# A change to a kernel

A Trainium2 kernel in Tile for eight cores. Each change is traced through the code before it is run; then its result is given, and at the end why.

## The inputs

From the reference program:

~~~python
D_MODEL = 1024
BATCH = 1
SEQ = 256
DEPTH = 1
CHUNK = 64
Q_BLOCK = 128
A_HEADS = 8
A_HEAD_DIM = 64
A_WIDTH = A_HEADS * A_HEAD_DIM
IDX_HEADS = 8
IDX_DIM = 64
IDX_TOPK_MAX = 256
B_HEADS = 4
B_QK_DIM = 64
B_V_DIM = 128
B_QK_WIDTH = B_HEADS * B_QK_DIM
B_WIDTH = B_HEADS * B_V_DIM
MIX_WIDTH = A_WIDTH + B_WIDTH
IN_WIDTH = 3 * A_WIDTH + IDX_HEADS * IDX_DIM + IDX_DIM + IDX_HEADS + 2 * B_QK_WIDTH + 2 * B_WIDTH
REL_BUCKETS = 32
REL_MAX_DIST = 128
N_EXPERTS = 32
TOP_K = 4
D_FF = 1024
SWIGLU_LIMIT = 7.0
SWIGLU_ALPHA = 1.702
ROPE_BASE = 10000.0
RMS_EPS = 1e-5
LN_EPS = 1e-6
kernel_name = "hybrid_dsa_retention_moe_block"
_drawn_inputs = setup_float32
def setup_float32(seed: int = 0) -> dict:
    key = jax.random.key(0)
    ks = jax.random.split(key, 16)
    f32 = jnp.float32
    def nrm(k, shape, scale):
        return jax.random.normal(k, shape, f32) * scale
    return {
        "x": nrm(ks[0], (BATCH, SEQ, D_MODEL), 1.0),
        "norm1_gain": 1.0 + nrm(ks[1], (DEPTH, D_MODEL), 0.02),
        "w_in": nrm(ks[2], (DEPTH, D_MODEL, IN_WIDTH), D_MODEL ** -0.5),
        "rel_bias": nrm(ks[3], (REL_BUCKETS, A_HEADS), 0.5),
        "idx_k_ln_gain": 1.0 + nrm(ks[4], (DEPTH, IDX_DIM), 0.02),
        "idx_k_ln_bias": nrm(ks[5], (DEPTH, IDX_DIM), 0.02),
        "ret_gn_gain": 1.0 + nrm(ks[6], (DEPTH, B_WIDTH), 0.02),
        "w_out": nrm(ks[7], (DEPTH, MIX_WIDTH, D_MODEL), MIX_WIDTH ** -0.5),
        "norm2_gain": 1.0 + nrm(ks[8], (DEPTH, D_MODEL), 0.02),
        "w_router": nrm(ks[9], (DEPTH, D_MODEL, N_EXPERTS), D_MODEL ** -0.5),
        "b_router": nrm(ks[10], (DEPTH, N_EXPERTS), 0.01),
        "w_mlp1": nrm(ks[11], (DEPTH, N_EXPERTS, D_MODEL, 2 * D_FF), D_MODEL ** -0.5),
        "b_mlp1": nrm(ks[12], (DEPTH, N_EXPERTS, 2 * D_FF), 0.01),
        "w_mlp2": nrm(ks[13], (DEPTH, N_EXPERTS, D_FF, D_MODEL), D_FF ** -0.5),
        "b_mlp2": nrm(ks[14], (DEPTH, N_EXPERTS, D_MODEL), 0.01),
        "final_gain": 1.0 + nrm(ks[15], (D_MODEL,), 0.02),
    }
def setup_float32(seed=0):
    import zlib
    import numpy as np
    out = dict(_drawn_inputs(seed))
    spreads = {}
    factors = {'b_mlp1': 8.0, 'b_mlp2': 8.0, 'final_gain': 2.863}
    for name, (base, spread) in spreads.items():
        noise = np.random.default_rng([zlib.crc32(name.encode()), seed]).standard_normal(out[name].shape)
        drawn = base * np.exp(spread * noise) if base else spread * noise
        out[name] = jnp.asarray(drawn.astype(out[name].dtype))
    for name, factor in factors.items():
        out[name] = (out[name] * factor).astype(out[name].dtype)
    return out
def setup_inputs():
    return {k: jnp.asarray(v).astype(jnp.bfloat16) for k, v in setup_float32(0).items()}
~~~

## The kernel

This version passes the check below. Parts that the changes do not touch are left out, as marked.

~~~python
from contextlib import ExitStack
import numpy as np
from concourse import mybir
import concourse.bass as bass
F16 = mybir.dt.float16
F32 = mybir.dt.float32
I32 = mybir.dt.int32
BF = mybir.dt.bfloat16
AF = mybir.ActivationFunctionType
OP = mybir.AluOpType
AX = mybir.AxisListType
CORES = ("core_a", "core_b", "hbm")
WINDOW = 1024
CAP = 64
GROUPS = [list(range(8))]
SYNC = mybir.DependencyInfo(mybir.DependencyClass.Sync, mybir.DependencyReason.DATA)
def input_shard_spec():
    return {
        "rel_bias": (None, CORES),
        "ret_gn_gain": (None, CORES),
        "w_out": (None, None, CORES),
        "w_router": (None, CORES, None),
        "w_mlp1": (None, CORES, None, None),
        "b_mlp1": (None, CORES, None),
        "w_mlp2": (None, CORES, None, None),
        "b_mlp2": (None, CORES, None),
    }
def _bucket(rel):
    n = abs(rel)
    b = 16 if rel > 0 else 0
    if n < 8:
        return b + n
    for i, lim in enumerate((12, 16, 23, 32, 46, 64, 91)):
        if n < lim:
            return b + 8 + i
    return b + 15
def _tables():
    inv = (1.0 / (np.float32(10000.0) ** np.linspace(0.0, 1.0, 32, dtype=np.float32))).astype(np.float32)
    ang = np.arange(256, dtype=np.float32)[:, None] * inv[None, :]
    cos = np.cos(ang).T
    sin = np.sin(ang).T
    rope = np.zeros((64, 256 + 256 + 64), np.float16)
    rope[:, 0:256] = np.concatenate([cos, cos], 0)
    rope[:, 256:512] = np.concatenate([sin, sin], 0)
    for i in range(32):
        rope[i + 32, 512 + i] = -1.0
        rope[i, 512 + i + 32] = 1.0
    lg = np.log(1.0 - 2.0 ** (-5.0 - np.arange(4)))
    dec = np.stack([lg.astype(np.float16), (lg - lg.astype(np.float16)).astype(np.float16)], 1).reshape(4, 2, 1)
    hot = np.zeros((32, 384), np.float16)
    for j in range(383):
        hot[_bucket(j - 255), j] = 1.0
    sel = np.zeros((4, 4, 64), np.float16)
    for e in range(4):
        sel[e, e] = 1.0
    return rope, dec, hot, sel.reshape(4, 256)
def kernel(tc, ins, outs):
    nc = tc.nc
    V, S, G, PE = nc.vector, nc.scalar, nc.gpsimd, nc.tensor
    pid = nc.partition_id()
    pid_loads = {}
    for i in nc.cur_bb.bb.instructions:
        pid_loads[i.engine] = i
    NOSYNC = mybir.DependencyInfo(mybir.DependencyClass.NoSync, mybir.DependencyReason.DATA)
    def behind(ins, first):
        tc.add_manual_dep(ins, first.name, NOSYNC, reason="issue order")
        return ins
    rope_c, dec_c, hot_c, sel_c = _tables()
    rope_d = nc.inline_tensor(rope_c, name="rope_c")
    dec_d = nc.inline_tensor(dec_c, name="dec_c")
    hot_d = nc.inline_tensor(hot_c, name="hot_c")
    sel_d = nc.inline_tensor(sel_c, name="sel_c")
    w_in = ins["w_in"][0].rearrange("(p k) n -> p k n", p=128)
    x = ins["x"][0]
    def ev(i, out, in_, scale=None):
        if i % 2 == 0:
            if scale is None:
                V.tensor_copy(out, in_)
            else:
                V.tensor_scalar(out, in_, scale, None, OP.mult)
        else:
            if scale is None:
                S.activation(out, in_, AF.Copy)
            else:
                S.activation(out, in_, AF.Copy, scale=scale)
    with (
        tc.tile_pool(name="big", bufs=1) as big,
        tc.tile_pool(name="keep", bufs=1) as keep,
        tc.tile_pool(name="dr", bufs=1, space=bass.MemoryType.DRAM) as dr,
        ExitStack() as early_pools,
    ):
        ch = early_pools.enter_context(tc.tile_pool(name="ch", bufs=1))
        R0, R3 = 0, 32768 * 3 + 32768
        off = [R3]
        def early(shape, dt, name):
            n = int(np.prod(shape[1:])) * mybir.dt.size(dt)
            t = big.tile(shape, dt, name=name, offset=off[0])
            off[0] += (n + 31) // 32 * 32
            assert off[0] <= R3 + 32768, name
            return t
        xt = early([128, 2, 1024], BF, "xt")
# ... lines 102 to 106 left out
        ht = early([128, 2, 1024], F16, "ht")
        kw = early([16, 8, 72], BF, "kw")
        assert off[0] <= R3 + 22528
        off[0] = R3 + 22528
        recvp = early([128, 8, 128], F16, "recvp")
        mixall = early([128, 8, 256], F16, "mixall")
        qiT = early([64, 8, 192], F16, "qiT")
        stream = []
        def load(dst, src, size):
            i = nc.sync.dma_start(out=dst, in_=src)
            stream.append((i, size))
            tot = size
            for j in range(len(stream) - 2, -1, -1):
                tot += stream[j][1]
                if tot > WINDOW + (256 if len(stream) < 12 else 0):
                    tc.add_manual_dep(i.ins, stream[j][0].ins.name, SYNC, reason="stream window")
                    break
        behind(S.preload_act_table_set("natural_log_exp_and_others").ins, pid_loads[mybir.EngineType.Activation])
        for t in range(2):
            nc.sync.dma_start(out=xt[:, t, :], in_=x.rearrange("(p t) d -> p t d", t=2)[:, t, :])
        S.dma_start(out=kw[:], in_=ins["w_in"][0].rearrange("(r a k) n -> r a k n", a=16, k=8)[bass.ds(pid, 1), :, :, 2048:2120].rearrange("r a k n -> (r a) k n"))
        i = S.dma_start(out=widx[:], in_=w_in[:, :, bass.ds(1536 + pid * 64, 64)])
        stream.append((i, 240))
        wo = ch.tile([128, 8, 128], BF, name="wo")
        load(wo[:], ins["w_out"][0].rearrange("(p b) d -> p b d", b=8), 256)
        w1, w2 = {}, {}
        def weights(e, o):
            t = big.tile([128, 8, 2048], BF, name=f"w1_{e}", offset=o)
            return [t[:, :, 512 * n:512 * n + 512] for n in range(4)]
        w1[0] = weights(0, 0)
        load(w1[0][0][:, 0:2, :], ins["w_mlp1"][0, 0].rearrange("(k p) f -> p k f", p=128)[:, 0:2, 0:512], 256)
        g1 = ch.tile([128, 8], BF, name="g1")
        nc.sync.dma_start(out=g1[:], in_=ins["norm1_gain"][0].rearrange("(p k) -> p k", k=8))
        kind, odd, high = pid // 2, pid % 2, pid // 4
        last = (kind + 1) // 4
        o = kind * 512 + odd * 256 + last * 1608
        for k in range(0, 8, 4):
            load(wpr[:, k:k + 4, 0:256], w_in[:, k:k + 4, bass.ds(o, 256)], 256)
        for j in range(2):
            o = 2120 + 256 * kind - 192 * last + (128 + 64 * j) - 128 * odd + 64 * j * high + 128 * (high * (1 - odd))
            load(wpr[:, :, 256 + 64 * j:320 + 64 * j], w_in[:, :, bass.ds(o, 64)], 240)
        cst = keep.tile([128, 448], F16, name="cst")
        ident, flip, tri, iota = (cst[:, 0:128], cst[:, 128:256], cst[:, 256:384], cst[:, 384:448])
        one = keep.tile([128, 128], F16, name="one")
        behind(G.memset(one[:], 1.0).ins, pid_loads[mybir.EngineType.Pool])
        G.affine_select(ident, one[:], [[1, 128]], OP.is_equal, 0.0, base=0, channel_multiplier=-1)
        G.affine_select(flip, one[:], [[1, 128]], OP.is_equal, 0.0, base=-127, channel_multiplier=1)
        G.affine_select(tri, one[:], [[1, 128]], OP.is_ge, 0.0, base=0, channel_multiplier=-1)
        G.iota(iota, [[1, 64]], base=1, channel_multiplier=0, allow_small_or_imprecise_dtypes=True)
        hot = ch.tile([32, 384], F16, name="hot")
        G.dma_start(out=hot[:], in_=hot_d[:, :])
        rb = ch.tile([32, 1], BF, name="rb")
        G.dma_start(out=rb[:], in_=ins["rel_bias"][:, :])
        rope = ch.tile([128, 576], F16, name="rope")
        G.dma_start(out=rope[64:128, :], in_=rope_d[:, :])
        dec = ch.tile([128, 256], F16, name="dec")
        row = ch.tile([2, 33], F16, name="row")
        G.dma_start(out=row[:, 32:33], in_=dec_d[bass.ds(pid // 2, 1)].rearrange("o p n -> p (o n)"))
        dist = ch.tile([128, 256], F16, name="dist")
        G.iota(dist[:], [[1, 256]], base=0, channel_multiplier=-1, allow_small_or_imprecise_dtypes=True)
        for e, o in ((1, 32768), (2, 98304)):
            w1[e] = weights(e, o)
        for e, o in ((0, 65536), (1, 65536 + 16384), (2, 0), (3, 16384)):
            w2[e] = None
        def wsrc(name, e):
            return ins[name][0, e].rearrange("(k p) f -> p k f", p=128)
        def load_rows(dst, src, width, per, first=0):
            for k in range(first, 8, per):
                load(dst[:, k:k + per, :], src[:, k:k + per, :], per * width // 4)
        for e in range(2):
            for n in range(4):
                load_rows(w1[e][n], wsrc("w_mlp1", e)[:, :, 512 * n:512 * n + 512], 512, 2, 2 if e + n == 0 else 0)
        for e, o in ((0, 65536), (1, 65536 + 16384)):
            w2[e] = big.tile([128, 8, 1024], BF, name=f"w2_{e}", offset=o)
            load_rows(w2[e], wsrc("w_mlp2", e), 1024, 1)
        pin = tc.keep_in_program_order
        pkf = keep.tile([128, 2, 81], F32, name="pk")
        bb = keep.tile([128, 2, 2, 1024], BF, name="bb")
        pkall = keep.tile([128, 8, 162], F32, name="pkall")
        pk = pkf[:].bitcast(F16)
        with (
            tc.tile_pool(name="ps", bufs=8, space=bass.MemoryType.PSUM) as ps,
            tc.collective(replica_groups=GROUPS, shared_outs=[recvp[:], qiT[:], mixall[:], pkall[:], wkw[:]], sems=5) as cc,
        ):
            sem_q, sem_m, sem_p, sem_a, sem_w = cc.sems
            def bank(shape, dt, name):
                return ps.tile(shape, dt, name=name, tag="b")
            identb = ch.tile([128, 128], BF, name="identb")
            behind(V.tensor_copy(identb[:], ident).ins, pid_loads[mybir.EngineType.DVE])
            ep = ch.tile([128, 3], F32, name="ep")
            V.memset(ep[:, 2:3], 1.0)
            V.memset(ep[:, 0:1], 1e-5)
            V.memset(ep[:, 1:2], 1e-6)
            inc = cc.remote_dma_broadcast_einops(wkw[:].rearrange("p k n -> p (k n)"), kw[:].rearrange("a k n -> a (k n)"), remote_sem=sem_w, repeat="R a f -> S (R a) f")
            cc.wait_inc(sem_w, inc, acquire=[wkw[:]])
            prm = ch.tile([2, 128], BF, name="prm")
            G.dma_start(out=prm[0:1, :], in_=bass.AP(ins["idx_k_ln_gain"][:].tensor, 0, [[64, 1], [0, 2], [1, 64]]))
            G.dma_start(out=prm[1:2, :], in_=bass.AP(ins["idx_k_ln_bias"][:].tensor, 0, [[64, 1], [0, 2], [1, 64]]))
            xs = ch.tile([128, 2, 128], BF, name="xs")
            G.tensor_copy(xs[:], xt[:, :, bass.ds(pid * 128, 128)])
            wr = ch.tile([128, 32], BF, name="wr")
            G.dma_start(out=wr[:], in_=ins["w_router"][0])
            br = keep.tile([128, 33], F32, name="br")
            brow = ch.tile([1, 32], BF, name="brow")
            G.dma_start(out=brow[:], in_=ins["b_router"][:, :])
            b1 = keep.tile([4, 2048], BF, name="b1")
            G.dma_start(out=b1[:], in_=ins["b_mlp1"][0])
            sel = keep.tile([4, 256], F16, name="sel")
            G.dma_start(out=sel[:], in_=sel_d[:, :])
            gn1f = ch.tile([128, 8], F32, name="gn1f")
            lngf = ch.tile([128, 2], F32, name="lngf")
            prmf2 = keep.tile([128, 10], F32, name="prmf2")
            gn2f, gn2of = prmf2[:, 0:8], prmf2[:, 8:9]
            def warm(n, pool, after=None, **kw):
                if after is not None:
                    with tc.issue_after(after.ins):
                        warm(n, pool, **kw)
                    return
                pw = pool.tile([128, 512], F32, name="pw", **kw)
                for i in range(n):
                    PE.matmul(pw[:, 0:448], ident, cst[:], start=True, stop=True)
            warm(9, ps, tag="b")
            ss = ch.tile([128, 2], F32, name="ss")
            rs = ch.tile([128, 2], F32, name="rs")
            S.activation(ht[:, 0, :], xt[:, 0, :], AF.Square, accum_out=ss[:, 0:1])
            pin(V.scalar_tensor_tensor(ht[:, 1, :], xt[:, 1, :], 1.0, xt[:, 1, :], OP.mult, OP.mult, accum_out=ss[:, 1:2]))
            S.activation(rs[:], ss[:], AF.Ln, scale=1.0 / 1024, bias=ep[:, 0:1])
            S.activation(rs[:], rs[:], AF.Exp, scale=-0.5)
            for t in range(2):
                nrm = V.tensor_scalar(ht[:, t, :], xt[:, t, :], rs[:, t:t + 1], None, OP.mult)
            with tc.issue_after(nrm.ins):
                V.tensor_copy(gn1f[:], g1[:])
            for k2 in range(4):
                tp = bank([128, 2, 256], F16, "tp")
                for k in range(2):
                    for t in range(2):
                        kk = 2 * k2 + k
                        PE.transpose(tp[:, k, 128 * t:128 * t + 128], ht[:, t, kk::8], ident)
                for k in range(2):
                    kk = 2 * k2 + k
                    ev(kk, hT[:, kk, :].rearrange("c (p t) -> c t p", t=2), tp[:, k, :].rearrange("c (t p) -> c t p", t=2), gn1f[:, kk:kk + 1])
            qim = ch.tile([64, 192], F16, name="qim")
            kin = ch.tile([128, 2, 64], F16, name="kin")
            kiT = ch.tile([64, 256], F16, name="kiT")
            wi = ch.tile([128, 2, 8], F16, name="wi")
            kst = ch.tile([128, 2, 6], F32, name="kst")
            kmv = ch.tile([128, 2, 2], F32, name="kmv")
            krs = ch.tile([128, 2], F32, name="krs")
            pq = bank([64, 192], F32, "pq")
            for k in range(8):
                PE.matmul(pq[:], widx[:, k, :], hT[:, k, 64:256], start=k == 0, stop=k == 7)
            V.tensor_copy(qim[:], pq[:])
            inc = cc.remote_dma_broadcast_einops(qiT[:], qim[:], remote_sem=sem_q, repeat="R p f -> S p R f")
            cc.wait_inc(sem_q, inc, acquire=[qiT[:]])
            pki = bank([128, 2, 72], F32, "pki")
            for t in range(2):
                for k in range(8):
                    lk = PE.matmul(pki[:, t, :], hT[:, k, 128 * t:128 * t + 128], wkw[:, k, :], start=k == 0, stop=k == 7)
            V.tensor_copy(wi[:], pki[:, :, 64:72])
            for t in range(2):
                V.bn_stats(kst[:, t, :], pki[:, t, 0:64])
                V.bn_aggr(kmv[:, t, :], kst[:, t, :])
            S.activation(krs[:], kmv[:, :, 1], AF.Ln, bias=ep[:, 1:2])
            kex = S.activation(krs[:], krs[:], AF.Exp, scale=-0.5)
            for t in range(2):
                V.tensor_scalar(kin[:, t, :], pki[:, t, 0:64], kmv[:, t, 0:1], krs[:, t:t + 1], OP.subtract, OP.mult)
            dwA = ch.tile([128, 8, 128], F16, name="dwA")
            dwB = big.tile([128, 8, 64], F16, name="dwB", offset=R3 + 2048)
            G.tensor_tensor(dwB[64:128], cst[64:128, 64:128].unsqueeze(1).to_broadcast([64, 8, 64]), wi[64:128, 0, :].unsqueeze(2).to_broadcast([64, 8, 64]), OP.mult)
            G.tensor_tensor(dwA[:], ident.unsqueeze(1).to_broadcast([128, 8, 128]), wi[:, 1, :].unsqueeze(2).to_broadcast([128, 8, 128]), OP.mult)
            pu = bank([1, 384], F32, "pu")
            rbh = ch.tile([32, 1], F16, name="rbh")
            with tc.issue_after(nrm.ins):
                V.tensor_copy(rbh[:], rb[:])
            pprm = bank([128, 2], BF, "pprm")
            with tc.issue_after(lk.ins):
                pin(PE.transpose(pprm[:], prm[:], identb[0:2, 0:2]))
            with tc.issue_after(kex.ins):
                V.tensor_copy(lngf[:], pprm[:])
            pin(PE.matmul(pu[:], rbh[:], hot[:], start=True, stop=True))
            us = ch.tile([1, 384], F16, name="us")
            S.activation(us[:], pu[:], AF.Copy)
            ud = dr.tile([1, 384], F16, name="ud")
            G.dma_start(out=ud[:], in_=us[:])
            tf = ch.tile([128, 256], F16, name="tf")
            uda = ud[:]
            G.dma_start(out=tf[:], in_=bass.AP(uda.tensor, uda.offset, [[1, 128], [1, 256]]))
            prm2 = ch.tile([10, 128], BF, name="prm2")
            G.memset(prm2[:], 1.0)
            G.dma_start(out=prm2[9:10, 64:128], in_=ins["ret_gn_gain"][:, :])
            G.dma_start(out=prm2[0:8, :], in_=ins["norm2_gain"][0].rearrange("(k p) -> k p", p=128))
            G.dma_start(out=prm2[8:9, :], in_=ins["norm2_gain"][0].rearrange("(k p) -> k p", p=128)[bass.ds(pid, 1), :])
            b2 = keep.tile([4, 1024], BF, name="b2")
            G.dma_start(out=b2[:], in_=ins["b_mlp2"][0])
            PIECES = ((0, 512), (512, 256), (768, 256))
            selq = keep.tile([4, 128], F16, name="selq")
            G.affine_select(selq[:].rearrange("p (a b) -> p a b", b=4), one[0:4].rearrange("p (a b) -> p a b", b=4), [[0, 32], [1, 4]], OP.is_equal, 0.0, base=0, channel_multiplier=-1)
            fgq = keep.tile([4, 256], BF, name="fgq")
            gf = keep.tile([128, 256], F32, name="gf")
            fgt = ins["final_gain"][:].tensor
            for (c0, w) in PIECES:
                G.dma_start(out=fgq[:, c0 // 4:(c0 + w) // 4], in_=bass.AP(fgt, c0, [[w // 4, 4], [1, w // 4]]))
            prj = [bank([128, 384], F32, "prj") for _ in range(2)]
            sp = big.tile([128, 8, 2, 64], F16, name="sp", offset=R3 + 4096)
            def project(t, ks):
                for k in ks:
                    pin(PE.matmul(prj[t][:], hT[:, k, 128 * t:128 * t + 128], wpr[:, k, :], start=k == 0, stop=k == 7))
            project(0, range(8))
            project(1, range(2))
            tk = bank([64, 256], F16, "tk")
            for t in range(2):
                pin(PE.transpose(tk[:, 128 * t:128 * t + 128], kin[:, t, :], ident))
            project(1, range(2, 8))
            for t in range(2):
                mine4 = sp[:, bass.ds(odd * 4, 4), t, :]
                other4 = sp[:, bass.ds(4 - odd * 4, 4), t, :].rearrange("p (j d) c -> p j d c", d=2)
                own = prj[t][:, 0:256].rearrange("p (i c) -> p i c", c=64)
                two = prj[t][:, 256:384].rearrange("p (j c) -> p j c", c=64).unsqueeze(2).to_broadcast([128, 2, 2, 64])
                if t == 0:
                    behind(S.activation(mine4, own, AF.Copy).ins, kex.ins)
                    S.activation(other4, two, AF.Copy)
                else:
                    V.tensor_copy(mine4, own)
                    V.tensor_copy(other4, two)
            inc_a = cc.remote_dma_broadcast_einops(recvp[:], sp[:].rearrange("p s t c -> p s (t c)"), remote_sem=sem_a, rearrange="R p S f -> S p R f")
            S.activation(kiT[:], tk[:], AF.Identity, scale=lngf[0:64, 0:1], bias=lngf[0:64, 1:2])
            rA = big.tile([128, 8, 256], F16, name="rA", offset=oht)
            rB = big.tile([128, 8, 128], F16, name="rB", offset=R3)
            for g2 in range(2):
                pd = bank([128, 4, 128], F32, "pdb")
                for j in range(4):
                    PE.matmul(pd[64:128, j, :], qiT[:, 4 * g2 + j, 0:64], kiT[:, 0:128], start=True, stop=True)
                if g2:
                    V.tensor_scalar(rB[64:128, 4 * g2:4 * g2 + 4, :], pd[64:128], 0.0, None, OP.max)
                else:
                    S.activation(rB[64:128, 4 * g2:4 * g2 + 4, :], pd[64:128], AF.Relu)
            for g2 in range(4):
                pd = bank([128, 2, 256], F32, "pd")
                for j in range(2):
                    PE.matmul(pd[:, j, :], qiT[:, 2 * g2 + j, 64:192], kiT[:], start=True, stop=True)
# ... lines 347 to 349 left out
                else:
                    S.activation(dst, pd[:], AF.Relu)
            sB = bank([128, 128], F32, "sB")
            sA = bank([128, 256], F32, "sA")
            for h in range(8):
                PE.matmul(sB[64:128, :], dwB[64:128, h, :], rB[64:128, h, :], start=h == 0, stop=h == 7)
            for h in range(8):
                PE.matmul(sA[:], dwA[:, h, :], rA[:, h, :], start=h == 0, stop=h == 7)
            WA = ch.tile([128, 256], F32, name="WA")
            WB = ch.tile([128, 128], F32, name="WB")
            G.memset(WB[0:64, 0:64], -3e38)
            G.memset(WB[0:64, 64:128], -1e30)
            G.memset(WA[0:64, 192:256], -1e30)
            S.activation(WB[64:128, :], sB[64:128, :], AF.Copy)
            S.activation(WA[:, 0:192], sA[:, 0:192], AF.Copy)
            wal = S.activation(WA[64:128, 192:256], sA[64:128, 192:256], AF.Copy)
            pbr = bank([128, 33], F32, "pbr")
            pin(PE.matmul(pbr[:, 0:32], one[0:1, :], brow[:], start=True, stop=True))
            pin(PE.matmul(pbr[:, 32:33], one[0:2, :], row[:, 32:33], start=True, stop=True))
            behind(S.activation(br[:], pbr[:], AF.Copy).ins, wal.ins)
            bx = behind(S.activation(dec[:], dist[:], AF.Exp, scale=br[:, 32:33]).ins, wal.ins)
            G.affine_select(dec[:], dec[:], [[1, 256]], OP.is_ge, 0.0, base=0, channel_multiplier=-1)
            for i in range(8):
                pb = bank([128, 512], F32, "pb")
                pin(PE.matmul(pb[:], sel[:, 128 * (i // 4):128 * (i // 4) + 128], b1[:, 512 * (i % 4):512 * (i % 4) + 512], start=True, stop=True))
                behind(S.activation(bb[:, i // 4, :, 256 * (i % 4):256 * (i % 4) + 256], pb[:].rearrange("p (f two) -> p two f", two=2), AF.Copy).ins, bx)
            cc.wait_inc(sem_a, inc_a, acquire=[recvp[:]])
            stat = big.tile([128, 4, 2, 2, 64], F16, name="stat", offset=R3 + 6272)
# ... lines 378 to 380 left out
            qkT = ch.tile([128, 2, 256], F16, name="qkT")
            for m in range(2):
                pq = bank([128, 256], F16, "pqk")
                for t in range(2):
                    PE.transpose(pq[:, 128 * t:128 * t + 128], stat[:, m, t].rearrange("p o c -> p (o c)"), ident)
                S.activation(qkT[:, m, :], pq[:], AF.Copy, scale=0.125 if m == 0 else 1.0)
            t1 = ch.tile([128, 512], F16, name="t1")
            G.tensor_tensor(t1[64:128, :].rearrange("p (a b) -> p a b", a=2), qkT[64:128], rope[64:128, 0:256].unsqueeze(1).to_broadcast([64, 2, 256]), OP.mult)
            prt = bank([128, 512], F32, "prt")
            PE.matmul(prt[64:128, :], rope[64:128, 512:576], qkT[64:128].rearrange("p a b -> p (a b)"), start=True, stop=True)
            rq = ch.tile([128, 2, 256], F16, name="rq")
            t2 = big.tile([128, 512], F16, name="t2", offset=R3 + 3072)
            V.tensor_tensor(t2[64:128, :].rearrange("p (a b) -> p a b", a=2), prt[64:128, :].rearrange("p (a b) -> p a b", a=2), rope[64:128, 256:512].unsqueeze(1).to_broadcast([64, 2, 256]), OP.mult)
            V.tensor_tensor(rq[64:128].rearrange("p a b -> p (a b)"), t1[64:128, :], t2[64:128, :], OP.add)
            gg = ch.tile([128, 2, 64], F32, name="gg")
            sg = ch.tile([128, 2, 64], F32, name="sg")
# ... lines 397 to 402 left out
            m8 = ch.tile([128, 16, 8], F32, name="m8")
            lg = ch.tile([128, 384], F32, name="lg")
            ex = ch.tile([128, 384], F16, name="ex")
            mx = ch.tile([128, 2], F32, name="mx")
            sm = ch.tile([128, 2], F32, name="sm")
            pl = bank([128, 384], F32, "pl")
            def probs(t, W, a, b):
                V.tensor_scalar(lg[:, a:b], W[:], -1e35, 1e30, OP.is_lt, OP.mult)
                V.scalar_tensor_tensor(lg[:, a:b], lg[:, a:b], -1e30, pl[:, a:b], OP.add, OP.add)
                V.tensor_reduce(mx[:, t:t + 1], lg[:, a:b], AX.X, OP.max, negate=True)
                S.activation(ex[:, a:b], lg[:, a:b], AF.Exp, bias=mx[:, t:t + 1], accum_out=sm[:, t:t + 1])
            for it in range(8):
                V.max(m8[64:128, 8 + it, :], WB[64:128, :])
                V.match_replace(WB[64:128, :], m8[64:128, 8 + it, :], WB[64:128, :], -3e38)
            pin(PE.matmul(pl[:, 0:128], qkT[0:64, 0, 0:128], qkT[0:64, 1, 0:128], start=True, stop=False))
            pin(PE.matmul(pl[:, 0:128], flip, tf[:, 128:256], start=False, stop=True))
            pin(PE.matmul(pl[:, 128:384], qkT[0:64, 0, 128:256], qkT[0:64, 1, :], start=True, stop=False))
            pin(PE.matmul(pl[:, 128:384], flip, tf[:], start=False, stop=True))
            mt = ch.tile([128, 2, 128], F16, name="mt")
            pst = bank([128, 384], F32, "pst")
            PE.matmul(pst[:, 0:256], rq[64:128, 1, 0:128], rq[64:128, 0, :], start=True, stop=True)
            PE.matmul(pst[:, 256:384], rq[64:128, 1, 128:256], rq[64:128, 0, 128:256], start=True, stop=True)
            sT = ch.tile([128, 384], F16, name="sT")
            V.tensor_tensor(sT[:, 0:256], pst[:, 0:256], dec[:], OP.mult)
            V.tensor_tensor(sT[:, 256:384], pst[:, 256:384], dec[:, 0:128], OP.mult)
            py = bank([128, 2, 128], F32, "py")
            PE.matmul(py[:, 0, :], sT[:, 0:128], stat[:, 2:4, 0, 1, :], start=True, stop=True)
            PE.matmul(py[:, 1, :], sT[:, 128:256], stat[:, 2:4, 0, 1, :], start=True, stop=False)
# ... lines 431 to 434 left out
            yst = ch.tile([128, 2, 6], F32, name="yst")
            ymv = ch.tile([128, 2, 2], F32, name="ymv")
            yrs = ch.tile([128, 2], F32, name="yrs")
            yn = ch.tile([128, 2, 64], F32, name="yn")
# ... lines 439 to 446 left out
            probs(0, WB, 0, 128)
            pe_ = bank([128, 3, 128], F16, "peT")
            eT = ch.tile([128, 3, 128], F16, name="eT")
            po = bank([128, 2, 64], F32, "po")
            PE.transpose(pe_[:, 0, :], ex[:, 0:128], ident)
            S.activation(eT[:, 0, :], pe_[:, 0, :], AF.Copy)
            PE.matmul(po[:, 0, :], eT[:, 0, :], stat[:, 2, 0, 0, :], start=True, stop=True)
            pprm2 = bank([128, 10], BF, "pprm2")
            PE.transpose(pprm2[:], prm2[:], identb[0:10, 0:10])
            S.activation(prmf2[:], pprm2[:], AF.Copy)
            wrg = ch.tile([128, 32], F16, name="wrg")
            G.tensor_scalar(wrg[:], wr[:], gn2of, None, OP.mult)
# ... lines 459 to 469 left out
            for t in range(2):
                V.tensor_scalar(mt[:, t, 0:64], po[:, t, :], sm[:, t:t + 1], None, OP.mult)
            pm = bank([128, 256], F16, "pm")
            for t in range(2):
                mm = PE.transpose(pm[:, 128 * t:128 * t + 128], mt[:, t, :], ident)
            mine = ch.tile([128, 256], F16, name="mine")
# ... lines 476 to 480 left out
            warm(9, ps, after=mm, tag="b")
            px = bank([128, 2, 128], F32, "px")
            pxT = bank([128, 256], F32, "pxT")
            for t in range(2):
                for r in range(8):
# ... lines 486 to 490 left out
            x1T = ch.tile([128, 256], F16, name="x1T")
            S.activation(x1T[:], pxT[:], AF.Copy)
            plg = bank([128, 2, 32], F32, "plg")
            for t in range(2):
                PE.matmul(plg[:, t, :], x1T[:, 128 * t:128 * t + 128], wrg[:], start=True, stop=True)
            V.tensor_tensor(pk[:, :, 0:128], px[:], xs[:], OP.add)
            sq = ch.tile([128, 128], F32, name="sq")
# ... lines 498 to 505 left out
        for n in range(4):
            w1[3].append(big.tile([128, 8, 512], BF, name=f"w1_3_{n}", offset=R3 + 8192 * n)[:])
            for e in (2, 3):
                load_rows(w1[e][n], wsrc("w_mlp1", e)[:, :, 512 * n:512 * n + 512], 512, 2)
        with (
            tc.tile_pool(name="mo", bufs=1) as mo,
            tc.tile_pool(name="pz", bufs=1, space=bass.MemoryType.PSUM) as pz,
        ):
            po = [[pz.tile([128, 512], F32, name=f"po{t}{hf}", tag=f"po{t}{hf}") for hf in range(2)] for t in range(2)]
            id8 = mo.tile([128, 128], F16, name="id8")
# ... lines 516 to 521 left out
            red = mo.tile([128, 2, 33], F32, name="red")
            V.tensor_reduce(red[:, :, 0:32], pv4[:, :, :, 128:160].rearrange("p r t c -> p t c r"), AX.X, OP.add)
            V.tensor_reduce(red[:, :, 32], pvf[:, :, 80, :], AX.X, OP.add)
            ep2 = mo.tile([128, 1], F32, name="ep2")
            V.memset(ep2[:], 1e-5)
            rs2 = mo.tile([128, 2], F32, name="rs2")
            S.activation(rs2[:], red[:, :, 32], AF.Ln, scale=1.0 / 1024, bias=ep2[:])
            S.activation(rs2[:], rs2[:], AF.Exp, scale=-0.5)
            lo = mo.tile([128, 2, 32], F32, name="lo")
            for t in range(2):
                V.scalar_tensor_tensor(lo[:, t, :], red[:, t, 0:32], rs2[:, t:t + 1], br[:, 0:32], OP.mult, OP.add)
            t8 = mo.tile([128, 2, 8], F32, name="t8")
            for t in range(2):
                V.max(t8[:, t, :], lo[:, t, :])
            msk = mo.tile([128, 2, 32], F32, name="msk")
            V.tensor_tensor(msk[:], lo[:], t8[:, :, 3:4].to_broadcast([128, 2, 32]), OP.is_ge)
            mown = mo.tile([128, 2, 4], F16, name="mown")
            V.tensor_copy(mown[:], msk[:, :, bass.ds(pid * 4, 4)])
            ppos = pz.tile([128, 2, 4], F32, name="ppos", tag="t")
# ... lines 541 to 544 left out
            pos = mo.tile([128, 2, 4], F32, name="pos")
            V.tensor_tensor(pos[:], ppos[:], mown[:], OP.mult)
            cnt = mo.tile([128, 1], F32, name="cnt")
            V.tensor_reduce(cnt[:], ppos[:, 1, :], AX.X, OP.max)
            cnti = mo.tile([128, 1], I32, name="cnti")
            V.tensor_copy(cnti[:], cnt[:])
            P = mo.tile([128, 2, 4, 64], F16, name="P")
# ... lines 552 to 554 left out
            ET = mybir.EngineType
            QS = [ET.PE, ET.DVE, ET.Activation, ET.Pool, ET.SP]
# ... lines 557 to 559 left out
            hg = mo.tile([128, 8, 256], F16, name="hg")
            for r2 in range(4):
                ph = pz.tile([128, 2, 256], F32, name="ph", tag=("z", "z", "y", "t")[r2], bufs=2 if r2 < 2 else 1)
# ... lines 563 to 571 left out
            ex4 = mo.tile([128, 2, 32], F32, name="ex4")
            nm = mo.tile([128, 2], F32, name="nm")
            V.tensor_scalar(nm[:], t8[:, :, 0], -1.0, None, OP.mult)
            gs = mo.tile([128, 2], F32, name="gs")
# ... lines 576 to 581 left out
            cmb = mo.tile([128, 2, 4], F32, name="cmb")
            for t in range(2):
                V.tensor_scalar(cmb[:, t, :], ex4[:, t, bass.ds(pid * 4, 4)], gs[:, t:t + 1], None, OP.mult)
            cmh = mo.tile([128, 2, 4], F16, name="cmh")
            V.tensor_copy(cmh[:], cmb[:])
            Pg = mo.tile([128, 2, 4, 64], F16, name="Pg")
# ... lines 588 to 590 left out
            pgT = mo.tile([128, 2, 2, 128], F16, name="pgT")
            pg = pz.tile([128, 2, 2, 128], F16, name="pg", tag="t")
# ... lines 593 to 596 left out
            cT = mo.tile([4, 2, 128], F16, name="cT")
            pc = pz.tile([4, 2, 128], F16, name="pc", tag="y")
# ... lines 599 to 602 left out
            def swiglu(z, dst, tmp=None, bias=None):
                zz = z[:].rearrange("p (f two) -> p f two", two=2)
                gl, ln, sg2 = tmp or [mo.tile([128, 256], F16, name=q, tag=q, bufs=2) for q in ("gl", "ln", "sg2")]
# ... lines 606 to 615 left out
            pgf = pz.tile([128, 256], F32, name="pgf", tag="t")
            PE.matmul(pgf[:], selq[:], fgq[:], start=True, stop=True)
            V.tensor_copy(gf[:], pgf[:])
            pa = pz.tile([128, 2, 2, 128], F16, name="pa", tag="t")
            acts = []
            def up(pr, between=None, before_turn=None):
                es = (2 * pr, 2 * pr + 1)
                act = mo.tile([128, 1024], F16, name="act", tag="act", bufs=2)
                aT = mo.tile([128, 8, 128], F16, name="aT", tag="aT", bufs=2)
                def turn(n):
                    for j in range(2):
                        PE.transpose(pa[:, n % 2, j, :], act[:, 256 * n + 128 * j:256 * n + 128 * j + 128], ident)
                    ev(n, aT[:, 2 * n:2 * n + 2, :], pa[:, n % 2])
                for n in range(4):
                    z = pz.tile([128, 512], F32, name="z", tag="z", bufs=2)
# ... lines 631 to 642 left out
                if before_turn:
                    before_turn(aT)
                    for j in range(2):
                        pin(PE.transpose(pa[:, 1, j, :], act[:, 768 + 128 * j:896 + 128 * j], ident))
                    V.tensor_copy(aT[:, 6:8, :], pa[:, 1])
                else:
# ... lines 649 to 652 left out
            for e, o in ((2, 0), (3, 16384)):
                w2[e] = big.tile([128, 8, 1024], BF, name=f"w2_{e}", offset=o)
            parts = [(n, e, k, k + st) for n, st in ((0, 2), (1, 4)) for e in (2, 3) for k in range(0, 8, st)]
            for n, e, k0, k1 in parts + [(2, 2, 0, 4), (2, 3, 0, 4), (2, 2, 4, 8), (2, 3, 4, 6), (2, 3, 6, 8)]:
                c0, w = PIECES[n]
                load(w2[e][:, k0:k1, c0:c0 + w], wsrc("w_mlp2", e)[:, k0:k1, c0:c0 + w], (k1 - k0) * w // 4)
            def down(y, aT, pr, c0, w, js=range(8), pin=lambda i: i, es=(0, 1)):
                for j in js:
                    for i in es:
                        pin(PE.matmul(y[64 * i:64 * i + 64, 0:w], aT[:, j, 64 * i:64 * i + 64], w2[2 * pr + i][:, j, c0:c0 + w], start=j == 0, stop=j == 7))
            yb0 = mo.tile([128, 1024], F16, name="yb0")
            def first(hf):
                y = pz.tile([128, 512], F32, name="y", tag="y")
                down(y, aT0, 0, 512 * hf, 512)
                ev(hf, yb0[:, 512 * hf:512 * hf + 512], y[:])
            def head(aT):
                y0.append(pz.tile([128, 512], F32, name="y", tag="y"))
                down(y0[0], aT, 1, 0, 512, range(6), pin)
            y0 = []
            def between(n):
                if n == 0:
                    first(1)
                elif n == 1:
                    for t in range(2):
                        for hf in range(2):
                            o = po[t][hf][:]
                            PE.matmul(o, cT[:, t, :], b2[:, 512 * hf:512 * hf + 512], start=False, stop=True, skip_group_check=True)
                            PE.matmul(o, pgT[:, 0, t, :], yb0[:, 512 * hf:512 * hf + 512], start=False, stop=True, skip_group_check=True)
# ... lines 681 to 683 left out
            with fits.Else():
                o = 32768 + 8704
                st = big.tile([128, 8, 512], BF, name="st", offset=o)
                hTa = big.tile([128, 8, 256], F16, name="hTa", offset=o + 8192)
                acf = big.tile([128, 2, 1024], F16, name="acf", offset=o + 12288)
                aTf = big.tile([128, 8, 256], F16, name="aTf", offset=o + 16384)
                zs = big.tile([128, 512], F32, name="zs", offset=o + 20480)
                zf = [pz.tile([128, 512], F32, name="zf", tag="z", bufs=2) for _ in range(2)]
                tmp = [big.tile([128, 256], F16, name=f"tmp{i}", offset=o + 22528 + 512 * i) for i in range(3)]
                dg = mo.tile([128, 2, 128], F16, name="dg")
                for t in range(2):
                    V.tensor_scalar(dg[:, t, :], ident, rs2[:, t:t + 1], None, OP.mult)
                ov = mo.tile([128, 2, 4], F32, name="ov")
# ... lines 697 to 703 left out
                ove = mo.tile([128, 2], F32, name="ove")
                selx = mo.tile([4, 128], F16, name="selx")
                with tc.For_i(0, 4, 1) as e:
                    V.tensor_copy(ove[:].unsqueeze(2), ov[:, :, bass.ds(e, 1)])
                    for i in range(2):
                        V.tensor_copy(selx[:, 64 * i:64 * i + 64], sel[:, bass.ds(64 * e, 64)])
# ... lines 710 to 731 left out
            tc.add_manual_dep(pre.ins, last[0].ins.name, mybir.DependencyInfo(mybir.DependencyClass.NoSync, mybir.DependencyReason.DATA), reason="table after the last sigmoid")
            yp, recv, fall = [], [], []
            off2 = 32768
            def late(shape, dt, name):
                nonlocal off2
                t = big.tile(shape, dt, name=name, offset=off2)
                off2 += (int(np.prod(shape[1:])) * mybir.dt.size(dt) + 31) // 32 * 32
                return t
            for n, (c0, w) in enumerate(PIECES):
# ... lines 741 to 748 left out
            fo = [mo.tile([128, 128], F16, name="fo0"), mo.tile([128, 64], F16, name="fo1"), mo.tile([128, 35], F32, name="fo2")]
            fj = mo.tile([128, 128], F16, name="fj")
            held = mo.tile([1, 1], BF, name="held")
            spr = late([128, 2, 256], F16, "spr")
            sh = {"q": 4, "t": 2}
            with tc.collective(replica_groups=GROUPS, shared_outs=[r[:] for r in recv] + [f[:] for f in fall], sems=6) as cc:
                sems = cc.sems
                incs = {}
                def out_of(n):
                    c0, w = PIECES[n]
                    if n:
                        S.activation(yb[:, c0:c0 + w], ys[n][:, 0:w], AF.Copy)
                    else:
                        V.tensor_copy(yb[:, c0:c0 + w], ys[n][:, 0:w])
                def scatter(n):
                    c0, w = PIECES[n]
                    for t in range(2):
                        o = po[t][c0 // 512][:, c0 % 512:c0 % 512 + w]
                        pin(PE.matmul(o, pgT[:, 1, t, :], yb[:, c0:c0 + w], start=False, stop=True, skip_group_check=True))
                        ev(t, yp[n][:, t, :], o)
                def send(n):
                    incs[n] = cc.remote_dma_broadcast_einops(recv[n][:], yp[n][:], remote_sem=sems[n], rearrange="R (S a) t (q c) -> S (a t q) R c", sizes={"q": 4})
                def reduce(n):
# ... lines 772 to 774 left out
                    if n == 2:
                        pd = pz.tile([128, w // 4], F32, name="pf2d", tag="z", bufs=2)
                        for r in range(8):
                            pin(PE.matmul(pd[:], ident, recv[n][:, r, :], start=r == 0, stop=r == 7))
                    pf = pz.tile([128, w // 4], F32, name=f"pf{n}", tag="tyz"[n], bufs=2 if n == 2 else 1)
                    for r in range(8):
                        pin(PE.matmul(pf[:], ident, recv[n][:, r, :], start=r == 0, stop=r == 7))
                    if n == 2:
                        V.tensor_tensor(fo[2][:].bitcast(F16)[:, 0:64], pf[:], gf[:, sl], OP.mult)
# ... lines 784 to 787 left out
                def share(n):
                    if n < 2:
                        incs[3 + n] = cc.remote_dma_broadcast_einops(fall[n][:], fo[n][:], remote_sem=sems[3 + n], repeat="R (a t q) c -> S (R a) t (q c)", sizes=sh)
                    else:
                        incs[5] = cc.remote_dma_broadcast_einops(fall[2][:], fo[2][:], remote_sem=sems[5], repeat="R (a t q) c -> S (R a) t q c", sizes=sh)
                hold = G.tensor_copy(held[:], w2[3][0:1, 3, 1023:1024])
                ys = y0 + [pz.tile([128, 512], F32, name="y", tag="z", bufs=2) for _ in range(2)]
                down(ys[0], aT1, 1, 0, 512, (6, 7), pin)
                out_of(0)
                psp = pz.tile([128, 2, 256], F32, name="psp", tag="t")
                for j in range(2):
                    pin(PE.matmul(psp[:, j, :], acts[1][64:128, 768 + 128 * j:896 + 128 * j], pgT[64:128, 1].rearrange("p t c -> p (t c)"), start=True, stop=True))
                S.activation(spr[:], psp[:], AF.Copy)
                for i in range(2):
                    down(ys[1], aT1, 1, 512, 256, range(8), pin, (i,))
                    if i == 0:
                        scatter(0)
                out_of(1)
                def tail(i, j):
                    pin(PE.matmul(ys[2][64 * i:64 * i + 64, 0:256], aT1[:, j, 64 * i:64 * i + 64], w2[2 + i][:, j, 768:1024], start=j == 0, stop=j == (7, 5)[i]))
                for i in range(2):
                    for j in range(4):
# ... lines 810 to 817 left out
                for j in range(2):
                    for t in range(2):
                        pin(PE.matmul(po[t][1][:, 256:512], spr[:, j, 128 * t:128 * t + 128], w2[3][:, 6 + j, 768:1024], start=False, stop=True, skip_group_check=True))
                scatter(2)
                send(2)
# ... lines 823 to 829 left out
                fs = mo.tile([128, 2], F32, name="fs")
                fr = mo.tile([128, 2], F32, name="fr")
# ... lines 832 to 834 left out
                for t in range(2):
                    S.activation(ob[:, t, 512:768], fall[1][:, t, :], AF.Copy, scale=fr[:, t:t + 1])
                for t in range(2):
                    V.tensor_scalar(ob[:, t, 0:512], fall[0][:, t, :], fr[:, t:t + 1], None, OP.mult)
# ... lines 839 to 846 left out
~~~

## The check

Each version is built for the chip and then run in the instruction-level simulator with its race detector on. The run must end, and the outputs must be finite and agree with the reference within bounds. A version can fail by a data race, a semaphore race, a deadlock, NaN or inf, wrong values, a read of memory that it has not written, or a refusal by the build. The simulator fills memory that was never written with NaN and refuses most reads of bytes that still belong to an earlier tile. Tile gives a tile its slot at its first write; tiles of one tag take their slots in the order in which the code first writes them, while other ready work may be reordered; a deadlock over slots is found when the kernel is built.

## Change 1, to the kernel above

~~~diff
--- before.py
+++ after.py
@@ -39,12 +39,7 @@
     ang = np.arange(256, dtype=np.float32)[:, None] * inv[None, :]
     cos = np.cos(ang).T
     sin = np.sin(ang).T
-    rope = np.zeros((64, 256 + 256 + 64), np.float16)
-    rope[:, 0:256] = np.concatenate([cos, cos], 0)
-    rope[:, 256:512] = np.concatenate([sin, sin], 0)
-    for i in range(32):
-        rope[i + 32, 512 + i] = -1.0
-        rope[i, 512 + i + 32] = 1.0
+    rope = np.concatenate([cos, sin], 1).astype(np.float16)
     lg = np.log(1.0 - 2.0 ** (-5.0 - np.arange(4)))
     dec = np.stack([lg.astype(np.float16), (lg - lg.astype(np.float16)).astype(np.float16)], 1).reshape(4, 2, 1)
     hot = np.zeros((32, 384), np.float16)
@@ -158,7 +153,7 @@
         rb = ch.tile([32, 1], BF, name="rb")
         G.dma_start(out=rb[:], in_=ins["rel_bias"][:, :])
         rope = ch.tile([128, 576], F16, name="rope")
-        G.dma_start(out=rope[64:128, :], in_=rope_d[:, :])
+        G.dma_start(out=rope[0:32, 0:512], in_=rope_d[:, :])
         dec = ch.tile([128, 256], F16, name="dec")
         row = ch.tile([2, 33], F16, name="row")
         G.dma_start(out=row[:, 32:33], in_=dec_d[bass.ds(pid // 2, 1)].rearrange("o p n -> p (o n)"))
@@ -274,6 +269,9 @@
             dwB = big.tile([128, 8, 64], F16, name="dwB", offset=R3 + 2048)
             G.tensor_tensor(dwB[64:128], cst[64:128, 64:128].unsqueeze(1).to_broadcast([64, 8, 64]), wi[64:128, 0, :].unsqueeze(2).to_broadcast([64, 8, 64]), OP.mult)
             G.tensor_tensor(dwA[:], ident.unsqueeze(1).to_broadcast([128, 8, 128]), wi[:, 1, :].unsqueeze(2).to_broadcast([128, 8, 128]), OP.mult)
+            G.memset(rope[64:128, 512:576], 0.0)
+            G.tensor_copy(rope[64:96, 544:576], cst[64:96, 64:96])
+            G.tensor_scalar(rope[96:128, 512:544], cst[96:128, 96:128], -1.0, None, OP.mult)
             pu = bank([1, 384], F32, "pu")
             rbh = ch.tile([32, 1], F16, name="rbh")
             with tc.issue_after(nrm.ins):
@@ -286,6 +284,9 @@
             pin(PE.matmul(pu[:], rbh[:], hot[:], start=True, stop=True))
             us = ch.tile([1, 384], F16, name="us")
             S.activation(us[:], pu[:], AF.Copy)
+            prc = bank([128, 512], F32, "prc")
+            pin(PE.matmul(prc[64:128, :], cst[0:32, 0:32].unsqueeze(1).to_broadcast([32, 2, 32]), rope[0:32, 0:512], start=True, stop=True))
+            behind(S.activation(rope[64:128, 0:512], prc[64:128, :], AF.Copy).ins, kex.ins)
             ud = dr.tile([1, 384], F16, name="ud")
             G.dma_start(out=ud[:], in_=us[:])
             tf = ch.tile([128, 256], F16, name="tf")
~~~

### Trace

1. The hunks in order.
   - `_tables`: `rope` goes from a [64, 576] table (cos twice, sin twice, rotation matrix) to [32, 512], fp16.
   - Load: the Pool DMA now fills `rope[0:32, 0:512]` instead of `rope[64:128, :]`. The SBUF tile keeps its [128, 576] shape.
   - After `dwA`: three Pool instructions write `rope[64:128, 512:576]`, the last two reading `cst`.
   - After `us`: a new PSUM tile `prc` [128, 512] F32 with tag "b", one pinned matmul into partitions 64 to 127, and one ScalarE copy into `rope[64:128, 0:512]`, ordered behind `kex`.

2. Table shape. `ang` is [256, 32], so `cos` and `sin` are each [32, 256] after `.T`, and joining on axis 1 gives [32, 512]. `dst` is `rope[0:32, 0:512]`, also [32, 512], and both are fp16, so no cast enters the DMA. The old assignment into an fp16 array rounded the same float32 values, so the table's numbers are unchanged.

3. Readers of `rope` in print besides the new matmul: `t1` reads `rope[64:128, 0:256]`, `prt` takes `rope[64:128, 512:576]`, and `t2` reads `rope[64:128, 256:512]`. All sit on partitions 64 to 127. The new writers must cover 64 x 576 elements: the ScalarE copy covers columns 0 to 511 and the Pool memset covers columns 512 to 575. No byte read is left unwritten.

4. Is the rotation matrix the same? Formerly row `i + 32`, column `512 + i` held -1, and row `i`, column `544 + i` held +1; the load put row r on partition 64 + r.
   - For i = 0: -1 at partition 96, column 512; +1 at partition 64, column 544.
   - New: `rope[64:96, 544:576]` takes `cst[64:96, 64:96]`, whose ones are at (64 + i, 64 + i), so they land at column 544 + i.
   - `rope[96:128, 512:544]` takes the block at 96 times -1, so -1 lands at (96 + i, 512 + i).
   - For i = 31: +1 at (95, 575), -1 at (127, 543), both as before.
   The remaining two 32 x 32 blocks stay 0 from the memset. The product leaves -0.0 off the diagonal, which adds nothing to a finite sum.

5. Could the copies overtake the memset, or read `cst` too early? `ident` is `cst[:, 0:128]`, written by an `affine_select` on Pool. The Trainium skill's GPSIMD page warns that consecutive Pool instructions are no barrier between Q7 cores. Here each core's 16 partitions are the same for the memset, the copy and the read of `cst` (source and destination both start at 64, or both at 96), so no core needs another core's bytes. Tile also records the write-after-write and read-after-write pairs. All operands are SBUF, which Pool may access. The order holds.

6. The matmul by hand. `lhsT` is `cst[0:32, 0:32].unsqueeze(1).to_broadcast([32, 2, 32])`: K = 32, with 2 x 32 = 64 columns. Column m = 32r + i is the unit vector at i.
   - Output row m is therefore table row i: m = 0 gives row 0, m = 31 row 31, m = 32 row 0, m = 63 row 31.
   - On partitions 64 to 127 that reproduces `[cos, cos]` in columns 0 to 255 and `[sin, sin]` in 256 to 511.
   Each sum has one nonzero term, an fp16 value times 1.0, so fp32 PSUM holds it exactly and the copy back to fp16 returns the same bits.

7. Legality of that matmul. Both inputs start at partition 0 and both are fp16. The output starts at 64 and is 64 wide, like `pd[64:128, j, :]`. N = 512 fp32 is 2 KiB, exactly one bank. `start=True` clears bits only in that bank's upper two quadrants, where no other group lives. The stationary operand has a zero-step middle dimension; the SBUF page says the partition comes from dim 0 and later dims are element steps along the partition, so steps 0 and 1 are encodable. With 64 columns the 128-weight fast load and its column-step limit do not apply. Whether the builder flattens a three-dim `lhsT` by its free size is not printed; the three-dim `rhs` `stat[:, 2:4, 0, 1, :]` against a two-dim output shows free dims being flattened for the moving side only. This remains a small build risk.

8. Who writes the matmul's inputs? `rope[0:32, 0:512]` comes from the early Pool-queue DMA, and `cst[0:32, 0:32]` from `ident`. Both precede the matmul in the trace, so Tile places the waits. That DMA depends on nothing PE produces, so a pinned PE wait for it ends.

9. Do slots of tag "b" jam? First writes run `pw`, four `tp`, `pq`, `pki`, `pprm`, `pu`, `prc`: `prc` is the tenth tile with eight slots.
   - If slots rotate, `prc` takes the second tile's slot, the first `tp`, released by its two `ev` copies long before.
   - The insertion moves every later tile one slot. `prj` now meet the second and third `tp`; `tk` meets the fourth.
   - The first `pdb` meets `pq`, released by `qim`. `pdb` reads `qiT`, which follows `qim` anyway.
   - The second `pdb` meets `pki`, released by `kin`. `pdb` needs `kiT`, which needs `tk`, which needs `kin`.
   - The first two `pd` meet `pprm` and `pu`, released by `lngf` and `us`; `lngf` already precedes `kiT`, and `us` waits only for the pinned `pu`.
   - The next `pd` meets `prc`, released by the ScalarE copy, which waits for `kex` and the matmul.
   No release needs a tile behind it.

10. Does the order edge form a cycle? The copy sits behind `kex`, which needs `kmv`, hence `pki` and `wkw`. None of these needs `prc`. The pinned sequence `pprm`, `pu`, `prc`, `project` runs forward only.

11. Could ScalarE collide with PE or Pool? `prc` owns its bank until the copy is done, and a later tile there waits for release. The copy writes columns 0 to 511 while Pool writes 512 to 575, so the bytes are disjoint. `t1` on Pool, `t2` on VectorE and `prt` on PE come later in the trace and read those bytes with waits made by Tile. The semaphores of `cc` are untouched.

12. Weighing. Values match element by element, every byte is written before its reader, and slots drain forward. The riskiest new access is the zero-step stationary operand in the `prc` matmul; its meaning closes with `to_broadcast([32, 2, 32])` giving 64 columns for `prc[64:128, :]`, and a refusal by the build would be the first failure if one came. The forecast is a pass.

Verdict before the run: it passes the check (chance of passing: 86 in 100).

### Result

The version was refused by the build.

~~~text
AssertionError: matmul: the stationary operand (lhsT) lowers to [[448, 32], [0, 2], [1, 32]], which must be a [K, M] pattern with exactly one free dimension (got 3 dims including the partition dim); slice or rearrange lhsT so its free dims merge (the compiler back end: "RHS AP can only have one free dimension")
~~~

## Trying a fix

Step 7 left this open: `cst[0:32, 0:32].unsqueeze(1).to_broadcast([32, 2, 32])` lowers to partition [448, 32] plus free [0, 2] and [1, 32], which cannot merge. A repair needs 64 real columns at one step; `rope[0:32, 512:576]` is unwritten, adds no space and lets one matmul fill both halves of `prc[64:128, :]`.

~~~diff
--- before.py
+++ after.py
@@ -273,4 +273,5 @@
             G.tensor_copy(rope[64:96, 544:576], cst[64:96, 64:96])
             G.tensor_scalar(rope[96:128, 512:544], cst[96:128, 96:128], -1.0, None, OP.mult)
+            G.tensor_copy(rope[0:32, 512:576].rearrange("p (a b) -> p a b", a=2), cst[0:32, 0:32].unsqueeze(1).to_broadcast([32, 2, 32]))
             pu = bank([1, 384], F32, "pu")
             rbh = ch.tile([32, 1], F16, name="rbh")
@@ -286,5 +287,5 @@
             S.activation(us[:], pu[:], AF.Copy)
             prc = bank([128, 512], F32, "prc")
-            pin(PE.matmul(prc[64:128, :], cst[0:32, 0:32].unsqueeze(1).to_broadcast([32, 2, 32]), rope[0:32, 0:512], start=True, stop=True))
+            pin(PE.matmul(prc[64:128, :], rope[0:32, 512:576], rope[0:32, 0:512], start=True, stop=True))
             behind(S.activation(rope[64:128, 0:512], prc[64:128, :], AF.Copy).ins, kex.ins)
             ud = dr.tile([1, 384], F16, name="ud")
~~~

`rope[0:32, 512:576]` has one free dimension of 64 columns, two identity blocks side by side, so the product is unchanged. The copy writes bytes that no other line touches except the `prc` matmul, which reads them, and it does not need `prc`. The remaining risk is a further build rule hidden behind the first, such as K = 32 against outputs at partition 64, or the Pool writes that start at 96. A pass is likelier. Chance of passing: 85 in 100.

The patched version passed the check.

The run confirms that one free dimension of 64 columns clears the refusal and that the outputs pass; the patched version was not run on a chip. The patch cures the fault and keeps the whole change. "no other line touches" rests partly on left-out lines. The copy is one more Pool instruction, written after `dwA`; it reads only `ident`. The try's "A repair needs 64 real columns at one step" holds only for a single matmul: two matmuls with `cst[0:32, 0:32]` as `lhsT`, one into `prc[64:96, :]` and one into `prc[96:128, :]`, would also have one free dimension each.

## Why change 1 failed

Two neighbouring free dimensions with counts above 1 merge only if the outer step equals the inner step times the inner count, here 1 * 32 = 32; this broadcast's outer step is 0. The rule that `lhsT` has one free dimension comes from the assertion. Before the change the load placed the full table on partitions 64 to 127, so no matmul had to duplicate rows and no broadcast stood on the stationary side.

On a chip. The build refuses this version, so no program exists and nothing reaches a chip.

The trace in hindsight. Step 7 went wrong. It wrote that "steps 0 and 1 are encodable" from the general SBUF rule on access patterns, although, by its own words, the printed code shows free dims being flattened "for the moving side only". It named the right operand and even the right failure, then left it as "a small build risk". Step 12 closed it with `to_broadcast([32, 2, 32])` giving 64 columns, which is a count of elements, not of dimensions.

The printed code offered a contrast: stationary operands such as `widx[:, k, :]`, `dwA[:, h, :]` and `selq[:]` have a single free dimension, while the three-dim `stat[:, 2:4, 0, 1, :]` stands on the moving side.

Step 5 is also wrong that each core's 16 partitions stay the same: Pool's cores are counted from the operand's start partition, so partitions 96 to 111 fall to one core in the memset that starts at 64, to another in the `tensor_scalar` that starts at 96, and to a third in the write of `ident` from 0. The order there rests on the dependencies that Tile records, not on the cores; this was not the fault that stopped the build.

Step 9's slot-by-slot pairing holds only under its own "If slots rotate", which the code does not state. The values in steps 2, 4 and 6 agree with the patched version, which passed.

To carry over. When a change gives a matmul a broadcast or reshaped `lhsT`, write out its [step, count] pairs and check that everything after the partition pair merges into one free dimension. A zero-step repeat before a unit-step run, both with counts above 1, never merges, even where the moving operand may have several dimensions.
